# A change to a kernel

A Trainium2 kernel in raw Bass for eight cores. Each change is traced through the code before it is run; then its result is given, and at the end why.

## The inputs

From the reference program:

~~~python
D_MODEL = 2048
BATCH = 1
SEQ = 8192
DEPTH = 1
DEC_BATCH = 128
DEC_SEQ = 8
PAST_LEN = 8192
HEAD_DIM = 64
N_Q_HEADS = 16
N_KV_HEADS = 4
GROUP = N_Q_HEADS // N_KV_HEADS
ATTN_WIDTH = N_Q_HEADS * HEAD_DIM
KV_WIDTH = N_KV_HEADS * HEAD_DIM
WINDOW = 128
BLOCK = 128
CONV_CH = D_MODEL // 2
CONV_WIDTH = 31
D_FF = 256 * (-(-8 * D_MODEL // (3 * 256)))
ROPE_THETA = 10000.0
LN_EPS = 1e-5
ALPHA = (2 * DEPTH) ** 0.25
BETA = (8 * DEPTH) ** -0.25
ATTN_SCALE = HEAD_DIM ** -0.5
NEG = -1e30
N_IN = ATTN_WIDTH + 2 * KV_WIDTH + 2 * CONV_CH + 2 * D_MODEL
SPLITS = tuple(np.cumsum([ATTN_WIDTH, KV_WIDTH, KV_WIDTH, CONV_CH, CONV_CH, D_MODEL]).tolist())
def setup_inputs(seed: int = 0) -> dict:
    key = jax.random.key(seed)
    ks = jax.random.split(key, 26)
    nbuf = min(WINDOW, PAST_LEN)
    f32 = jnp.float32
    def nrm(k, shape, scale):
        return jax.random.normal(k, shape, f32) * scale
    return {
        "x_prompt": nrm(ks[0], (BATCH, SEQ, D_MODEL), 1.0),
        "x_sample": nrm(ks[1], (DEC_BATCH, DEC_SEQ, D_MODEL), 1.0),
        "c_prompt": nrm(ks[2], (BATCH, D_MODEL), 1.0),
        "c_sample": nrm(ks[3], (DEC_BATCH, D_MODEL), 1.0),
        "cache_k_win": nrm(ks[4], (DEPTH, DEC_BATCH, nbuf, N_KV_HEADS, HEAD_DIM), 1.0),
        "cache_v_win": nrm(ks[5], (DEPTH, DEC_BATCH, nbuf, N_KV_HEADS, HEAD_DIM), 1.0),
        "state_conv": nrm(ks[6], (DEPTH, DEC_BATCH, CONV_WIDTH - 1, CONV_CH), 0.5),
        "w_ada": nrm(ks[7], (DEPTH, D_MODEL, 6 * D_MODEL), 0.5 * D_MODEL ** -0.5),
        "b_ada": nrm(ks[8], (DEPTH, 6 * D_MODEL), 0.1),
        "w_in": nrm(ks[9], (DEPTH, D_MODEL, N_IN), D_MODEL ** -0.5),
        "attn_sinks": nrm(ks[10], (DEPTH, N_Q_HEADS), 0.5),
        "w_dw": nrm(ks[11], (DEPTH, CONV_WIDTH, CONV_CH), CONV_WIDTH ** -0.5),
        "b_dw": nrm(ks[12], (DEPTH, CONV_CH), 0.01),
        "cn_gain": 1.0 + nrm(ks[13], (DEPTH, CONV_CH), 0.01),
        "cn_bias": nrm(ks[14], (DEPTH, CONV_CH), 0.01),
        "w_br_attn": nrm(ks[15], (DEPTH, ATTN_WIDTH, D_MODEL), BETA * ATTN_WIDTH ** -0.5),
        "w_br_conv": nrm(ks[16], (DEPTH, CONV_CH, D_MODEL), BETA * CONV_CH ** -0.5),
        "w_out": nrm(ks[17], (DEPTH, D_MODEL, D_MODEL), BETA * D_MODEL ** -0.5),
        "ln1_gain": 1.0 + nrm(ks[18], (DEPTH, D_MODEL), 0.01),
        "ln1_bias": nrm(ks[19], (DEPTH, D_MODEL), 0.01),
        "w_ffn_gate": nrm(ks[20], (DEPTH, D_MODEL, D_FF), D_MODEL ** -0.5),
        "w_ffn_up": nrm(ks[21], (DEPTH, D_MODEL, D_FF), D_MODEL ** -0.5),
        "w_ffn_down": nrm(ks[22], (DEPTH, D_FF, D_MODEL), BETA * D_FF ** -0.5),
        "ln2_gain": 1.0 + nrm(ks[23], (DEPTH, D_MODEL), 0.01),
        "ln2_bias": nrm(ks[24], (DEPTH, D_MODEL), 0.01),
    }
~~~

## The kernel

This version passes the check below. Parts that the changes do not touch are left out, as marked.

~~~python
import numpy as np
from contextlib import ExitStack
import concourse.bass as bass
import concourse.mybir as mybir
from concourse.bass_utils import run_bass_kernel_spmd
F32 = mybir.dt.float32
BF16 = mybir.dt.bfloat16
AF = mybir.ActivationFunctionType
ALU = mybir.AluOpType
AX = mybir.AxisListType
D = 2048
NCORE = 8
ALPHA = 2.0 ** 0.25
EPS = 1e-5
# ... lines 15 to 21 stand in the diff
FT = [(0, 16), (16, 32), (32, 44)]
TILES = [8, 0, 1, 2, 3, 4, 5, 6, 7]
ALL = (0, 1, 2, 3, 4, 5, 6, 7)
ATT = [("s", n, 0) for n in range(4)] + [("p", b, i) for b in range(8) for i in range(4)]
NU = len(ATT)
def start_order():
    out, t = [], 0
    for k in range(16):
        out.append(("ada", k % 2, k // 2))
        while t < 10 and (t + 1) * 16 <= (k + 1) * 10:
# ... lines 32 to 49 stand in the diff
        out.append(("br", j))
        if j + 3 < 16:
            out.append(("gate", j + 3))
    return out
def ffn_units(th):
    lo, hi = FT[th]
    if th > 0:
        return [(j, c) for j in range(lo, hi) for c in range(3)]
    return [(0, 0), (0, 1), "T7", (1, 0), (1, 1), "T8", (0, 2), (1, 2)] + [(j, c) for j in range(2, hi) for c in range(3)]
# ... lines 59 to 65 stand in the diff
            out.append(("gate", j))
        elif j % 2 == 0:
            out.append(("brw", j // 2))
    out += [("wo", k) for k in range(5, 8)]
# ... lines 70 to 76 left out
class Flag:
    def __init__(self, sem, at):
        self.sem, self.at, self.n = sem, at, 0
    def up(self, ins, key=None):
        ins.then_inc(self.sem, 1)
        self.n += 1
        if key is not None:
            self.at[key] = self.n
    def note(self, key):
        self.at[key] = self.n
class Landed:
    def __init__(self, sem, at):
        self.sem, self.at, self.n = sem, at, 0
    def up(self, ins, key=None):
        ins.then_inc(self.sem, 16)
        self.n += 16
        if key is not None:
            self.at[key] = self.n
    def note(self, key):
        self.at[key] = self.n
class Lane:
    def __init__(self, e, flag, final):
        self.e, self.flag, self.final, self.seen = e, flag, final, {}
    def wait_ge(self, flag, key):
        value = flag.at[key] if self.final else flag.at.get(key, 0)
        if value > self.seen.get(id(flag), 0):
            self.seen[id(flag)] = value
            self.e.wait_ge(flag.sem, value)
# ... lines 105 to 107 left out
    def go(self, ins, key=None):
        self.flag.up(ins, key)
    def step(self, ins, key=None):
        if self.flag.n > 0:
            ins._wait_ge(self.flag.sem, self.flag.n)
        self.flag.up(ins, key)
def emit(nc, at, bank, final):
    def din(name, shape):
        return nc.dram_tensor(name, list(shape), F32, kind="ExternalInput").ap()
    def dout(name, shape):
        return nc.dram_tensor(name, list(shape), F32, kind="ExternalOutput").ap()
    def dtmp(name, shape):
        return nc.dram_tensor(name, list(shape), F32, kind="Internal").ap()
# ... lines 121 to 127 left out
    stconv = din("stconv", [16, 30, 1024])
    w1 = din("w1", [14, 128, 4096])
    wgt = din("wgt", [16, 128, 4096])
    wbr = din("wbr", [8, 128, 4096])
    wo = din("wo", [8, 128, 4096])
# ... lines 133 to 140 stand in the diff
    lngb = din("lngb", [4, D])
    ropec = din("ropec", [128, 1280])
    ropes = din("ropes", [128, 1280])
    flagd = din("flagd", [128, 1])
    identd = din("identd", [128, 128])
# ... lines 146 to 155 left out
    modD = dtmp("modD", [2, 17, D])
    x1D = dtmp("x1D", [9, 128, D])
    with ExitStack() as st:
        def flag(name):
            return Flag(st.enter_context(nc.semaphore(name)), at.setdefault(name, {}))
        def landed(name):
            return Landed(st.enter_context(nc.semaphore(name)), at.setdefault(name, {}))
        def place(name, shape, dt, off):
            return nc.alloc_sbuf_tensor_at(name, list(shape), dt, offset=off)
        pe_done, act_done, dve_done = flag("pe_done"), flag("act_done"), flag("dve_done")
        ring_in = [landed(f"ring{i}_in") for i in range(NRING)]
        wo_in = [landed(f"wo{i}_in") for i in range(5)]
        dx_in, du_in = landed("dx_in"), landed("du_in")
# ... lines 169 to 176 stand in the diff
        x1_out = [landed(f"x1_{i}_out") for i in range(3)]
        gs_in, gp_in, lng_in, g2_in, lng2_in = landed("gs_in"), landed("gp_in"), landed("lng_in"), landed("g2_in"), landed("lng2_in")
        xr_in = [landed(f"xr{t}_in") for t in range(9)]
        ps = [st.enter_context(nc.psum_tensor(f"ps{i}", [128, 512], F32)) for i in range(8)]
        M0 = 16512
        TAB = M0 + 12800
# ... lines 183 to 189 left out
        DG = RO + 10240
# ... lines 191 to 195 left out
        def small(name, shape, dt=F32):
            size = int(np.prod(shape[1:])) * (4 if dt == F32 else 2)
            t = place(name, shape, dt, cur[0])
            cur[0] += -(-size // 32) * 32
            assert cur[0] <= TAB
            return t
        identb = small("identb", [128, 128], BF16)
        onesf = small("onesf", [128, 128])
# ... lines 204 to 210 stand in the diff
        nsink = small("nsink", [128, 5, 4])
        flg = small("flg", [128, 1])
        eps_t = small("eps_t", [128, 1])
        stats = small("stats", [128, 4, 6])
        mv = small("mv", [128, 2])
        rstd0 = small("rstd0", [128, 2])
        nmr0 = small("nmr0", [128, 2])
# ... lines 218 to 225 stand in the diff
        uT = place("uT", [128, 16, 1280], BF16, UT)
        qT = place("qT", [128, 8, 1152], BF16, QO)
        gluT = place("gluT", [128, 8, 1056], BF16, GLU)
# ... lines 229 to 238 left out
        diag = place("diag", [128, 31, 128], BF16, DG)
# ... lines 240 to 242 left out
        P = [place(f"P{i}", [128, 4, 256], BF16, TM + 2048 * i) for i in range(2)]
        PT = place("PT", [128, 4, 2, 128], BF16, TM + 4096)
# ... lines 245 to 278 left out
        def pool_program(e):
            pool = Lane(e, None, final)
            def load(*key):
                n = SLOT[key]
                if n >= NRING:
                    pool.wait_ge(pe_done, ("ring", n - NRING))
# ... lines 285 to 296 left out
                elif kind == "gate":
                    src = wgt[key[1]]
                elif kind == "brw":
                    src = wbr[key[1]]
                elif kind == "wo":
                    src = wo[key[1]]
                elif kind == "gu":
                    src = w4[key[1]]
                elif kind == "dn":
                    src = w5[key[1] * 8 + key[2] * 2 + key[3]]
                else:
                    src = w5[16 + key[1]]
                ring_in[n % NRING].up(e.dma_start(out=ring[n % NRING][:], in_=src), n)
            ident_in.up(e.dma_start(out=identb[:], in_=identd), "ident")
            for key in ORDER:
# ... lines 312 to 326 left out
                if key == ("brw", 7):
                    pool.wait_ge(pe_done, ("gate", 15))
                    for k in range(3, 5):
                        wo_in[k].up(e.dma_start(out=woR[k][:], in_=wo[k]), "all")
                if key == ("gu", 36):
                    pool.wait_ge(pe_done, ("down", 1))
                    dx_in.up(e.dma_start(out=dxR[:], in_=w5[16]), "all")
            pool.wait_ge(pe_done, ("gu", 43))
            du_in.up(e.dma_start(out=duR[:], in_=w5[21]), "all")
# ... lines 336 to 342 stand in the diff
                    sp.wait_ge(xs_in[t % 2], t - 2)
                xs_in[t % 2].up(e.dma_start(out=xs[t % 2][:], in_=xin[t]), t)
                if t == 1:
                    const_in.up(e.dma_start(out=flg[:], in_=flagd))
# ... lines 347 to 359 stand in the diff
            sp.wait_ge(dve_done, "kf")
# ... lines 361 to 375 stand in the diff
            for t in range(8):
                gs_in.up(e.dma_start(out=g1s[t * 16:(t + 1) * 16, :], in_=modD[0, 1:17, :]), "all")
            lng_in.up(e.dma_start(out=gain1[:], in_=lngb[0:1, :].broadcast_to([128, D])))
            lng_in.up(e.dma_start(out=bias1[:], in_=lngb[1:2, :].broadcast_to([128, D])), "all")
            sp.wait_ge(pe_done, ("br", 15))
# ... lines 381 to 383 left out
            for p in range(9):
                sp.wait_ge(dve_done, ("x1", p))
                x1_out[p % 3].up(e.dma_start(out=x1D[TILES[p]], in_=XS[p % 3][:]), p)
                if p + 3 < 9:
                    sp.wait_ge(act_done, ("z1", p))
                    sp.wait_ge(x1_out[p % 3], p)
                    xres_in[p % 3].up(e.dma_start(out=XS[p % 3][:], in_=xin[TILES[p + 3] + 1]), p + 3)
            sp.wait_ge(act_done, ("z1", 8))
            sp.wait_ge(pe_done, ("T1", 8))
            for k in range(3):
                sp.wait_ge(x1_out[k], 6 + k)
            sp.wait_ge(pe_done, ("gu", 4))
# ... lines 396 to 398 left out
            for t in range(9):
                sp.wait_ge(pe_done, ("gu", 5 + t))
                xr_in[t].up(e.dma_start(out=XR[:, t, :], in_=x1D[t]), "all")
            sp.wait_ge(pe_done, ("gu", 20))
# ... lines 403 to 405 left out
            sp.wait_ge(du_in, "all")
            lng2_in.up(e.dma_start(out=gain2[:], in_=lngb[2:3, :].broadcast_to([128, D])))
            lng2_in.up(e.dma_start(out=bias2[:], in_=lngb[3:4, :].broadcast_to([128, D])), "all")
            for t in range(9):
                sp.wait_ge(dve_done, ("y", t))
                y_out.up(e.dma_start(out=y_main[t], in_=XR[:, t, :]), "all")
            sp.wait_ge(y_out, "all")
            sp.wait_ge(copy_out, "all")
            sp.wait_ge(kv_out, "all")
            sp.wait_ge(gf_out[0], 6)
            sp.wait_ge(gf_out[1], 7)
        def pe_program(e):
            pe = Lane(e, pe_done, final)
            cursor, holder = {}, {}
            def take(u, among=ALL):
# ... lines 421 to 423 left out
                if b in holder:
                    for reader in (act_done, dve_done):
                        if ("free", holder[b]) in reader.at:
                            pe.wait_ge(reader, ("free", holder[b]))
# ... lines 428 to 430 left out
            def slot(*key):
                n = SLOT[key]
                pe.wait_ge(ring_in[n % NRING], n)
                return ring[n % NRING]
            def release(*key):
                pe_done.note(("ring", SLOT[key]))
            def group(out, pairs, u=None):
                for i, (lhsT, rhs) in enumerate(pairs):
                    ins = e.matmul(out, lhsT=lhsT, rhs=rhs, start=(i == 0), stop=(i == len(pairs) - 1))
                if u is not None:
                    pe_done.up(ins, u)
            def ada_cols(v, b, among):
                r = slot("ada", v, b)[:].rearrange("p (k c) -> p k c", c=256)
                u = ("ada", v, b)
                p = ps[take(u, among)]
                for jj in range(2):
                    for kc in range(16):
# ... lines 448 to 459 stand in the diff
                    pv = ps[b][:].bitcast(BF16).rearrange("p (k c) -> p k c", c=128)
                    for k8 in range(8):
                        kc = half * 8 + k8
                        ins = e.transpose(out=pv[:, k8, :], in_=ztile[:, kc * 128:(kc + 1) * 128], identity=identb[:])
                    pe_done.up(ins, (*u, half))
                pe_done.note(u)
            pe.wait_ge(ident_in, "ident")
# ... lines 467 to 473 left out
            def proj(name, i, chunks, ws):
                r = slot(name, i) if i is not None else slot(name)
                rv = r[:].rearrange("p (k c) -> p k c", c=256)
                for c, (lo, hi) in enumerate(chunks):
                    for w in ws:
                        u = (name, i, c, w)
                        p = ps[take(u)]
                        for kc in range(16):
                            pe.wait_ge(dve_done, ("u", kc))
                            ins = e.matmul(p[:, 0:hi - lo], lhsT=rv[:, kc, w * 128:(w + 1) * 128], rhs=uT[:, kc, lo:hi],
# ... lines 484 to 531 left out
            def values(n):
# ... lines 533 to 535 left out
                pe.wait_ge(act_done, ("free", ("PT", n)))
                for h in range(4):
                    if kind == "p":
                        for kt in range(2):
                            ins = e.matmul(p[:, h * 64:(h + 1) * 64], lhsT=PT[:, h, kt, :], rhs=vb[:, b + kt, h * 64:(h + 1) * 64],
                                           start=(kt == 0), stop=(kt == 1))
                    else:
                        s = 4 * b + h
                        for g in range(4):
                            row = slice(32 * g, 32 * g + 32)
                            e.matmul(p[row, h * 64:(h + 1) * 64], lhsT=PT[:, h, 0, row], rhs=vcb[:, s, g * 64:(g + 1) * 64], start=True, stop=False)
                            ins = e.matmul(p[row, h * 64:(h + 1) * 64], lhsT=PT[:, h, 1, row], rhs=vb[:, 9, g * 64:(g + 1) * 64], start=False, stop=True)
                pe_done.up(ins, u)
            def turn_o(n):
                kind, b, i = ATT[n]
                u = ("OT", n)
                pv = ps[take(u, (5,))][:].bitcast(BF16)
                if kind == "p":
                    for gp in range(2):
                        ins = e.transpose(out=pv[:, gp * 128:(gp + 1) * 128], in_=Ob[:, gp * 128:(gp + 1) * 128], identity=identb[:])
                else:
                    for h in range(4):
                        for half in range(2):
                            ins = e.transpose(out=pv[half * 64:(half + 1) * 64, h * 128:(h + 1) * 128], in_=Ob[:, h * 64:(h + 1) * 64], identity=identb[:])
                pe_done.up(ins, u)
            def conv(i8, c, h):
                u = ("conv", i8, c)
                if h == 0:
                    p = ps[take(u, (6, 7))]
                else:
                    p = ps[bank[u]]
                pe.wait_ge(dve_done, ("diag", i8, h))
                npc = 384 if c < 2 else 256
                c0 = CH[c][0] - 126
                for w in range(16 * h, 31 if h else 16):
                    ins = e.matmul(p[:, 0:npc], lhsT=diag[:, w, :], rhs=gluT[:, i8, c0 + w:c0 + w + npc], start=(w == 0), stop=(w == 30),
                                   skip_group_check=True)
                    if c == 2:
# ... lines 574 to 585 stand in the diff
                    scores(n + 1)
                if n > 0:
                    pe.wait_ge(dve_done, ("free", ("O", n - 1)))
                    turn_o(n - 1)
# ... lines 590 to 597 stand in the diff
            pe.wait_ge(dve_done, ("free", ("O", NU - 1)))
            turn_o(NU - 1)
            for kind, j in gate_order():
                if kind == "gate":
# ... lines 602 to 615 left out
                else:
                    r = slot("brw", j // 2)[:].rearrange("p (j k c) -> p j k c", j=2, c=128)
                    pe.wait_ge(dve_done, ("free", ("OT", NU - 1)))
# ... lines 619 to 629 left out
            for p, t in enumerate(TILES):
                for n in range(4):
# ... lines 632 to 634 left out
                    for kc in range(16):
                        k = 2 * n + kc // 8
                        if k < 5:
                            pe.wait_ge(wo_in[k], "all")
# ... lines 639 to 647 left out
            for th in range(3):
# ... lines 649 to 664 left out
                if th < 2:
                    for n in range(4):
                        ra, rb = slot("dn", th, n, 0), slot("dn", th, n, 1)
                        for t in range(9):
                            u = ("dn", th, n, t)
                            pe.wait_ge(dve_done, ("hT", hi - 1, t // 3))
# ... lines 671 to 675 left out
                else:
                    def last(u, p, kcs, n, t):
                        for kc in kcs:
                            k = kc // 2
                            if k == 0:
                                pe.wait_ge(dx_in, "all")
                            elif k == 5:
                                pe.wait_ge(du_in, "all")
# ... lines 684 to 698 left out
        def act_program(e):
            act = Lane(e, act_done, final)
            def psum(u):
                act.wait_ge(pe_done, u)
                return ps[bank.get(u, 0)]
            act.wait_ge(const_in, "all")
            act.go(e.activation(out=csT[:].rearrange("p k c -> p (k c)"), in_=craw[:], func=AF.Silu), "silu")
            def z0(t):
# ... lines 707 to 709 left out
                if t >= 2:
                    act.wait_ge(pe_done, ("T0", t - 2))
# ... lines 712 to 738 left out
            def exps(n):
                m = n % 2
                act.wait_ge(dve_done, ("negm", n))
                for h in range(4):
                    p = ps[bank.get(("S", n, h), 0)]
                    act.go(e.activation(out=P[m][:, h, :], in_=p[:, 0:256], func=AF.Exp, bias=sx[:, m, 1, h:h + 1], scale=0.125,
                                        accum_out=sx[:, m, 3, h:h + 1]), ("free", ("S", n, h)))
# ... lines 746 to 752 stand in the diff
                    act.wait_ge(gf_out[1], 7)
                p = ps[bank.get(("conv", i8, c), 0)]
                act.go(e.activation(out=Y[:, i8, c, :], in_=p[:, 0:384], func=AF.Identity, bias=cvT[:, i8, 0:1], scale=1.0), ("free", ("conv", i8, c)))
                if k >= 2:
# ... lines 757 to 763 stand in the diff
                act.go(e.activation(out=PT[:].rearrange("p h k q -> p (h k q)"), in_=p[:].bitcast(BF16), func=AF.Copy), ("free", u))
                for i8, c in later:
                    conv(i8, c)
                later = [(a[0], a[1]) for kind, *a in PIECES[n] if kind == "conv" and a[2] == 1]
# ... lines 768 to 807 left out
            def turned1(p):
# ... lines 809 to 813 left out
                for k8 in range(8):
                    kc = 8 + k8
# ... lines 816 to 843 left out
        def dve_program(e):
            dve = Lane(e, dve_done, final)
            def psum(u):
                dve.wait_ge(pe_done, u)
# ... lines 848 to 850 left out
            dve.wait_ge(const_in, "all")
            dve.go(e.tensor_scalar(out=bT[:, 1, :], in0=bT[:, 1, :], scalar1=1.0, scalar2=None, op0=ALU.add))
            dve.go(e.tensor_scalar(out=bT[:, 3, :], in0=bT[:, 3, :], scalar1=1.0, scalar2=None, op0=ALU.add), "bT")
# ... lines 854 to 863 stand in the diff
                dve.go(e.tensor_copy(out=uT[:, 8:16, t * 128:(t + 1) * 128], in_=p[:].bitcast(BF16).rearrange("p (k c) -> p k c", c=128)), ("free", u))
            def stat(t):
                dve.wait_ge(xs_in[t % 2], t)
# ... lines 867 to 883 left out
            dve.wait_ge(act_done, ("free", ("T0", 9, 0)))
# ... lines 885 to 897 left out
                        dve.go(e.tensor_tensor(out=gluT[:, i8, lo - 96:hi - 96], in0=p[:, 0:hi - lo], in1=sgt[k % 2][:, 0:hi - lo], op=ALU.mult), ("free", u))
# ... lines 899 to 904 left out
                        dve.step(e.tensor_tensor(out=gf[i8 % 2][:], in0=p[:, 0:384], in1=sgt[k % 2][:, 0:384], op=ALU.mult), ("free", u))
# ... lines 906 to 908 left out
            dve.wait_ge(rope_in, "all")
            def rope(name, i, c, lo, hi, dst_a, dst_b, fp):
# ... lines 911 to 914 left out
                dve.go(e.tensor_tensor(out=rt[1][:, 0:n], in0=pa[:, 0:n], in1=rsin[:, lo:hi], op=ALU.mult), ("free", ua))
                pb = psum(ub)
                dve.go(e.tensor_tensor(out=rt[2][:, 0:n], in0=pb[:, 0:n], in1=rsin[:, lo:hi], op=ALU.mult))
                dve.go(e.tensor_tensor(out=rt[3][:, 0:n], in0=pb[:, 0:n], in1=rcos[:, lo:hi], op=ALU.mult), ("free", ub))
                dve.step(e.tensor_tensor(out=dst_a, in0=rt[0][:, 0:n], in1=rt[2][:, 0:n], op=ALU.subtract))
                dve.go(e.tensor_tensor(out=dst_b, in0=rt[3][:, 0:n], in1=rt[1][:, 0:n], op=ALU.add), ("rope", name, i, c))
                if fp:
                    dve.go(e.tensor_tensor(out=kf[:, 0, :], in0=rt[0][:, n - 256:n], in1=rt[2][:, n - 256:n], op=ALU.subtract))
# ... lines 923 to 931 stand in the diff
                                     in_=qT[:, :, 1024:1152].rearrange("p (i a) (t s) -> p a i t s", a=2, s=16)[:, ab, :, :, :]), "qs")
            def biggest(n):
                m = n % 2
                dve.wait_ge(pe_done, ("S", n))
# ... lines 936 to 953 left out
            def turned_o(n):
                kind, b, i = ATT[n]
                u = ("OT", n)
                pv = psum(u)[:].bitcast(BF16)
                if kind == "p":
                    dve.go(e.tensor_copy(out=qT[:, 2 * i:2 * i + 2, b * 128:(b + 1) * 128], in_=pv[:, 0:256].rearrange("p (g q) -> p g q", g=2)), ("free", u))
# ... lines 960 to 994 stand in the diff
                if n + 1 < NU:
                    biggest(n + 1)
                if n > 0:
                    turned_o(n - 1)
                for i8, c in older:
# ... lines 1000 to 1020 stand in the diff
                    recip(n + 1)
            norm(NU - 1)
            for i8, c in older + later:
                sums(i8, c)
# ... lines 1025 to 1028 left out
                dve.step(e.tensor_copy(out=cm[:, c, :], in_=pm[:, 0:384]), ("free", ("stat", c, 0)))
                dve.step(e.tensor_tensor(out=cr[:, c, :], in0=cm[:, c, :], in1=cm[:, c, :], op=ALU.mult))
                pq = psum(("stat", c, 1))
                dve.step(e.tensor_tensor(out=cr[:, c, :], in0=pq[:, 0:384], in1=cr[:, c, :], op=ALU.subtract), ("free", ("stat", c, 1)))
                dve_done.note(("cvar", c))
            for c in range(3):
                dve.wait_ge(act_done, ("croot", c))
                dve.go(e.reciprocal(out=cr[:, c, :], in_=cr[:, c, :]))
                for i8 in range(8):
                    dve.step(e.tensor_tensor(out=Y[:, i8, c, :], in0=Y[:, i8, c, :], in1=cm[:, c, :], op=ALU.subtract))
                    dve.step(e.tensor_tensor(out=Y[:, i8, c, :], in0=Y[:, i8, c, :], in1=cr[:, c, :], op=ALU.mult), ("cnorm", c, i8))
            dve.wait_ge(act_done, ("convT", 2, 7))
            for j in range(16):
                for c in range(3):
                    ua, uc = ("br", j, c, 0), ("br", j, c, 1)
                    pa = psum(ua)
                    dve.wait_ge(act_done, ("free", ("gate", j, 1, c)))
                    dve.step(e.tensor_tensor(out=tA[:], in0=pa[:, 0:384], in1=sg[j % 3][:, 0, c * 384:(c + 1) * 384], op=ALU.mult), ("free", ua))
                    pc = psum(uc)
                    dve.go(e.tensor_tensor(out=tB[:], in0=pc[:, 0:384], in1=sg[j % 3][:, 1, c * 384:(c + 1) * 384], op=ALU.mult), ("free", uc))
# ... lines 1049 to 1053 left out
                dve.step(e.tensor_tensor(out=tW[:], in0=p[:], in1=G[:, cs], op=ALU.mult), ("free", u))
                dve.fence()
                dve.go(e.scalar_tensor_tensor(out=X[:, cs], in0=X[:, cs], scalar=first, in1=tW[:], op0=ALU.mult, op1=ALU.add, accum_out=col), key)
            def mean(pp, src, nsrc, dst, key):
                if nsrc > 1:
                    dve.step(e.tensor_reduce(out=ln[:, pp, 4:5], in_=src, axis=AX.X, op=ALU.add))
                    src = ln[:, pp, 4:5]
# ... lines 1061 to 1068 left out
            def before1(p):
                pp = p % 2
                dve.wait_ge(act_done, ("var1", p))
                dve.wait_ge(lng_in, "all")
# ... lines 1073 to 1097 left out
            for p in range(9):
                t = TILES[p]
                dve.wait_ge(gs_in if t == 8 else gp_in, "all")
# ... lines 1101 to 1113 left out
            def mult(j, c):
                k = FIDX[(j, c)]
                u = ("gu", j, c, 1)
                dve.wait_ge(act_done, ("free", ("gu", j, c, 0)))
                p = psum(u)
                jj = j % 16
                dve.go(e.tensor_tensor(out=hT[:, jj, c * 384:(c + 1) * 384], in0=p[:, 0:384], in1=(tA if k % 2 == 0 else tB)[:], op=ALU.mult), ("free", u))
                dve_done.note(("hT*", k))
                dve_done.note(("hT", j, c))
            for th in range(3):
# ... lines 1124 to 1129 left out
                if th < 2:
                    if th == 0:
                        dve.wait_ge(g2_in, "all")
                    for n in range(4):
                        cs = slice(n * 512, (n + 1) * 512)
                        for t in range(9):
                            u = ("dn", th, n, t)
                            p = psum(u)
                            if th == 0:
                                dve.wait_ge(xr_in[t], "all")
                            dve.step(e.tensor_tensor(out=tW[:], in0=p[:], in1=(g2s if t == 8 else g2p)[:, cs], op=ALU.mult), ("free", u))
# ... lines 1141 to 1145 left out
            def after(t):
                pp = t % 2
                dve.wait_ge(act_done, ("var3", t))
                dve.wait_ge(lng2_in, "all")
# ... lines 1150 to 1165 left out
    at, bank = {}, {}
# ... lines 1167 to 1184 left out
def kernel(x_prompt, x_sample, c_prompt, c_sample, cache_k_win, cache_v_win, state_conv,
# ... lines 1186 to 1197 left out
    w1 = np.stack([_tile_w(w_in0[:, cols], 256)[0] for cols in glu + [ks, np.arange(1280, 1536)] + qs])
    wgt = np.stack([_tile_w(w_in0[:, np.concatenate([3584 + np.arange(j * 128, (j + 1) * 128), 5632 + np.arange(j * 128, (j + 1) * 128)])], 256)[0]
                    for j in range(16)])
    rows = np.concatenate([((2 * gp + x) * 4 + i) * 64 + head for i in range(4) for gp in range(2) for x in range(2)])
    wba, wbc = f(w_br_attn)[0][rows], f(w_br_conv)[0]
    wbr = np.stack([_tile_units([m[:, j * 128:(j + 1) * 128] for j in (2 * p, 2 * p + 1) for m in (wba, wbc)]) for p in range(8)])
    wo = f(w_out)[0].reshape(2, 8, 128, 4, 512).transpose(3, 0, 2, 1, 4).reshape(8, 128, 4096)
    wg, wu = f(w_ffn_gate)[0], f(w_ffn_up)[0]
    w4 = np.stack([_tile_units([wg[:, j * 128:(j + 1) * 128], wu[:, j * 128:(j + 1) * 128]]) for j in range(44)])
    wd = f(w_ffn_down)[0].reshape(44, 128, D)
    w5 = np.concatenate([wd[0:32].reshape(2, 2, 8, 128, 4, 512).transpose(0, 4, 1, 3, 2, 5).reshape(16, 128, 4096),
# ... lines 1209 to 1216 stand in the diff
    sinkd = np.concatenate([sinkp, sinks], axis=1).reshape(128, 20)
    wdwd = f(w_dw)[0].reshape(31, 8, 128).transpose(2, 1, 0).reshape(128, 248)
    cvd = np.stack([f(b_dw)[0], f(cn_gain)[0], f(cn_bias)[0]]).reshape(3, 8, 128).transpose(2, 1, 0).reshape(128, 24)
    lngb = np.stack([f(ln1_gain)[0], f(ln1_bias)[0], f(ln2_gain)[0], f(ln2_bias)[0]])
    identd = np.eye(128, dtype=np.float32)
# ... lines 1222 to 1233 left out
    for c in range(NCORE):
# ... lines 1235 to 1238 left out
        pos = np.concatenate([c * 1024 - 128 + np.arange(1152), 8192 + np.arange(128) // 16])
        ang = pos.astype(np.float32)[None, :] * inv[np.arange(128) % 32][:, None]
        maskd = np.concatenate([m_prev, m_own, m_none if c == 0 else m_prev, m_own], axis=1)
        m = dict(xin=xin, cT=cvec.reshape(17, 16, 128).transpose(2, 1, 0).reshape(128, 272), kcTd=halves(ck),
# ... lines 1243 to 1249 stand in the diff
    if "nc" not in _CACHE:
        _CACHE["nc"] = build_nc()
    res = run_bass_kernel_spmd(_CACHE["nc"], in_maps, core_ids=list(range(NCORE)))
# ... lines 1253 to 1267 left out
    return tuple(np.ascontiguousarray(a).astype(np.float32) for a in out)
~~~

## The check

Each version is built for the chip and then run in the instruction-level simulator with its race detector on. The run must end, and the outputs must be finite and agree with the reference within bounds. A version can fail by a data race, a semaphore race, a deadlock, NaN or inf, wrong values, a read of memory that it has not written, or a refusal by the build. The simulator fills memory that was never written with NaN and refuses most reads of bytes that still belong to an earlier tile.

## Change 1, to the kernel above

~~~diff
--- before.py
+++ after.py
@@ -15,7 +15,6 @@
 NEG = -1e30
 RT2048 = 2048.0 ** 0.5
 NRING = 4
-NBSL = 5
 CH = [(128, 512), (512, 896), (896, 1280)]
 GCH = [(96, 512), (512, 896), (896, 1280)]
 KCH = [(0, 512), (512, 896), (896, 1280)]
@@ -32,18 +31,27 @@
             out.append(("T", t))
             t += 1
     return out
+CORD = (1, 2, 0, 3, 4, 5, 6, 7)
 def pieces():
-    late = [("ada", 2, b) for b in range(8)] + [("ada", v, b) for b in range(8) for v in (3, 4)] + [("ada", 5, b) for b in range(8)]
-    conv = [("conv", i8, c, h) for i8 in range(8) for c in range(3) for h in range(2)]
-    steps = [late[2 * n:2 * n + 2] for n in range(4)]
-    late = late[8:]
-    mixed = []
-    for k in range(24):
-        mixed += [conv[2 * k], conv[2 * k + 1], late[k]]
+    def rows(v):
+        out = []
+        for b in range(8):
+            out.append(("ada", v, b))
+            if b > 1 and b % 2 == 0:
+                out.append(("row", v, b // 2 - 1))
+        return out + [("row", v, 3)]
+    late = rows(2) + [("ada", v, b) for b in range(8) for v in (3, 4)] + rows(5)
+    conv = [("conv", i8, c, h) for i8 in CORD for c in range(3) for h in range(2)]
+    steps = [late[0:2], conv[0:2]]
+    late, conv = late[2:], conv[2:]
+    for n in (3, 3, 2, 2):
+        steps.append(conv[:n] + late[:2])
+        late, conv = late[2:], conv[n:]
+    nl, nc = len(late), len(conv)
     for n in range(32):
-        steps.append(mixed[72 * n // 32:72 * (n + 1) // 32])
+        steps.append(conv[nc * n // 32:nc * (n + 1) // 32] + late[nl * n // 32:nl * (n + 1) // 32])
     return steps
-PIECES = pieces()
+PRE_A, PRE_B, *PIECES = pieces()
 def gate_order():
     out = [("gate", 0), ("gate", 1), ("gate", 2)]
     for j in range(16):
@@ -59,7 +67,7 @@
 def ring_order():
     out = [("ada", v, b) for kind, v, b in [x for x in start_order() if x[0] == "ada"]]
     out += [("glu", i) for i in range(8)] + [("k",), ("v",)] + [("q", i) for i in range(4)]
-    for step in PIECES:
+    for step in [PRE_A, PRE_B] + PIECES:
         out += [p for p in step if p[0] == "ada"]
     for kind, j in gate_order():
         if kind == "gate":
@@ -133,8 +141,7 @@
     w4 = din("w4", [44, 128, 4096])
     w5 = din("w5", [22, 128, 4096])
     wa = din("wa", [48, 128, 4096])
-    badaT = din("badaT", [128, 64])
-    badar = din("badar", [2, D])
+    badaT = din("badaT", [128, 96])
     sinkd = din("sinkd", [128, 20])
     wdwd = din("wdwd", [128, 8 * 31])
     cvd = din("cvd", [128, 24])
@@ -169,8 +176,7 @@
         const_in, ident_in, mask_in, rope_in = landed("const_in"), landed("ident_in"), landed("mask_in"), landed("rope_in")
         state_in, cache_in = landed("state_in"), landed("cache_in")
         xs_in = [landed(f"xs{i}_in") for i in range(2)]
-        bsl_in = [landed(f"bsl{i}_in") for i in range(NBSL)]
-        row_out = [landed(f"row{i}_out") for i in range(2)]
+        row_out = landed("row_out")
         gf_out = [landed(f"gf{i}_out") for i in range(2)]
         kv_out, copy_out, y_out = landed("kv_out"), landed("copy_out"), landed("y_out")
         xres_in = [landed(f"xres{i}_in") for i in range(3)]
@@ -204,7 +210,9 @@
         csT = small("csT", [128, 16, 17], BF16)
         mod1 = small("mod1", [128, 2, 16, 17])
         mod2 = small("mod2", [128, 2, 16, 17])
-        bT = small("bT", [128, 4, 16])
+        mod3 = small("mod3", [128, 2, 16, 17])
+        bT = small("bT", [128, 6, 16])
+        identf = small("identf", [128, 128])
         wdwT = small("wdwT", [128, 8, 31])
         cvT = small("cvT", [128, 8, 3])
         sink = small("sink", [128, 5, 4])
@@ -218,8 +226,7 @@
         sx = small("sx", [128, 2, 6, 4])
         rs = small("rs", [128, 2, 4])
         ln = small("ln", [128, 2, 12])
-        rowsb = [small(f"rowsb{i}", [17, 256]) for i in range(2)]
-        bsl = [small(f"bsl{i}", [17, 256]) for i in range(2)] + [place(f"bsl{i}", [17, 256], F32, TAB + 1024 * (i - 2)) for i in range(2, NBSL)]
+        rowq = place("rowq", [17, 512], F32, TAB)
         tA = place("tA", [128, 384], F32, TAB)
         tB = place("tB", [128, 384], F32, TAB + 1536)
         tW = place("tW", [128, 512], F32, TAB)
@@ -336,7 +343,7 @@
         def sp_program(e):
             sp = Lane(e, None, final)
             const_in.up(e.dma_start(out=craw[:], in_=cT))
-            const_in.up(e.dma_start(out=bT[:], in_=badaT.rearrange("p (v c) -> p v c", v=4)))
+            const_in.up(e.dma_start(out=bT[:], in_=badaT.rearrange("p (v c) -> p v c", v=6)))
             for t in range(10):
                 if t >= 2:
                     sp.wait_ge(act_done, ("z", t - 2))
@@ -347,13 +354,9 @@
                     const_in.up(e.dma_start(out=wdwT[:], in_=wdwd.rearrange("p (i w) -> p i w", w=31)))
                     const_in.up(e.dma_start(out=cvT[:], in_=cvd.rearrange("p (i w) -> p i w", w=3)))
                     const_in.up(e.dma_start(out=sink[:], in_=sinkd.rearrange("p (i w) -> p i w", w=4)), "all")
+            rope_in.up(e.dma_start(out=identf[:], in_=identd))
             rope_in.up(e.dma_start(out=rcos[:], in_=ropec))
             rope_in.up(e.dma_start(out=rsin[:], in_=ropes), "all")
-            def bias_slice(k):
-                c0 = (k % 8) * 256
-                bsl_in[k % NBSL].up(e.dma_start(out=bsl[k % NBSL][:], in_=badar[k // 8:k // 8 + 1, c0:c0 + 256].broadcast_to([17, 256])), k)
-            for k in range(NBSL):
-                bias_slice(k)
             for i8 in range(8):
                 sp.wait_ge(dve_done, ("gf", i8))
                 gf_out[i8 % 2].up(e.dma_start(out=cnew[i8], in_=gf[i8 % 2][:, 226:384]), i8)
@@ -361,15 +364,11 @@
             kv_out.up(e.dma_start(out=knew, in_=kf[:]))
             sp.wait_ge(act_done, "vf")
             kv_out.up(e.dma_start(out=vnew, in_=vf[:]), "all")
-            for k in range(NBSL, 16 + NBSL):
-                sp.wait_ge(dve_done, ("row", k - NBSL))
-                c0 = ((k - NBSL) % 8) * 256
-                row_out[(k - NBSL) % 2].up(e.dma_start(out=modD[(k - NBSL) // 8, :, c0:c0 + 256], in_=rowsb[(k - NBSL) % 2][:]), k - NBSL)
-                if k < 16:
-                    sp.wait_ge(bsl_in[k % NBSL], k - NBSL)
-                    bias_slice(k)
-            for k in range(2):
-                sp.wait_ge(row_out[k], 14 + k)
+            for g in range(2):
+                for q in range(4):
+                    sp.wait_ge(dve_done, ("row", g, q))
+                    row_out.up(e.dma_start(out=modD[g, :, q * 512:(q + 1) * 512], in_=rowq[:]), (g, q))
+            sp.wait_ge(row_out, (1, 3))
             sp.wait_ge(act_done, ("convT", 2, 7))
             xres_in[0].up(e.dma_start(out=XS[0][:], in_=xin[9]), 0)
             sp.wait_ge(pe_done, ("gate", 15))
@@ -448,12 +447,14 @@
                         ins = e.matmul(p[:, jj * 32:jj * 32 + 17], lhsT=r[:, kc, jj * 128:(jj + 1) * 128], rhs=csT[:, kc, :], start=(kc == 0), stop=(kc == 15))
                 pe_done.up(ins, u)
                 release("ada", v, b)
-            def ada_rows(v, b, among):
-                r = slot("ada", v, b)[:].rearrange("p (k c) -> p k c", c=256)
-                u = ("ada", v, b)
+            def gate_row(v, q, among):
+                u = ("row", v, q)
                 p = ps[take(u, among)]
-                group(p[0:17, 0:256], [(csT[:, kc, :], r[:, kc, :]) for kc in range(16)], u)
-                release("ada", v, b)
+                for b in (2 * q, 2 * q + 1):
+                    pe.wait_ge(dve_done, ("free", ("ada", v, b)))
+                for k in range(4):
+                    ins = e.matmul(p[0:17, k * 128:(k + 1) * 128], lhsT=mod3[:, v // 4, 4 * q + k, :], rhs=identf[:], start=True, stop=True)
+                pe_done.up(ins, u)
             def turn(u, ztile):
                 for half in range(2):
                     b = take((*u, half))
@@ -574,12 +575,17 @@
                         ins = e.matmul(p[:, 256:384], lhsT=diag[:, w, :], rhs=gs[:, i8, w * 16:w * 16 + 128], start=False, stop=(w == 30),
                                        skip_group_check=True)
                 pe_done.up(ins, (*u, h))
+            for v, b in [a[1:] for a in PRE_A]:
+                ada_cols(v, b, (4,))
+            pe.wait_ge(rope_in, "all")
             pe.wait_ge(mask_in, "all")
             pe.wait_ge(cache_in, "all")
             pe.wait_ge(state_in, "all")
             pe.wait_ge(act_done, ("v", 9))
             pe.wait_ge(dve_done, "qs")
             scores(0)
+            for i8, c, h in [a[1:] for a in PRE_B]:
+                conv(i8, c, h)
             for n in range(NU):
                 turn_p(n)
                 if n + 1 < NU:
@@ -590,8 +596,8 @@
                 for kind, *a in PIECES[n]:
                     if kind == "conv":
                         conv(*a)
-                    elif a[0] in (2, 5):
-                        ada_rows(*a, (4,))
+                    elif kind == "row":
+                        gate_row(*a, (4,))
                     else:
                         ada_cols(*a, (4,))
                 values(n)
@@ -746,7 +752,7 @@
                 act_done.note(("exp", n))
                 act.go(e.activation(out=sx[:, m, 4, :], in_=sx[:, m, 2, :], func=AF.Exp), ("esk", n))
             def conv(i8, c):
-                k = 3 * i8 + c
+                k = 3 * CORD.index(i8) + c
                 act.wait_ge(pe_done, ("conv", i8, c, 1))
                 if k == 0:
                     act.wait_ge(gf_out[0], 6)
@@ -757,7 +763,7 @@
                     act.wait_ge(dve_done, ("sum", k - 2))
                 act.step(e.activation(out=sq[k % 2][:], in_=Y[:, i8, c, :], func=AF.Square), ("sq", k))
             exps(0)
-            later = []
+            later = [(a[0], a[1]) for kind, *a in PRE_B if a[2] == 1]
             for n in range(NU):
                 u = ("PT", n)
                 p = psum(u)
@@ -854,10 +860,10 @@
             dve.go(e.tensor_scalar(out=nsink[:], in0=sink[:], scalar1=-1.0, scalar2=None, op0=ALU.mult))
             def ada_cols(v, b):
                 u = ("ada", v, b)
-                dst, src = (mod1, v) if v < 2 else (mod2, v - 3)
+                dst, src, row = {0: (mod1, 0, 0), 1: (mod1, 1, 1), 2: (mod3, 0, 4), 3: (mod2, 0, 2), 4: (mod2, 1, 3), 5: (mod3, 1, 5)}[v]
                 p = psum(u)
                 dve.go(e.tensor_tensor(out=dst[:, src, 2 * b:2 * b + 2, :], in0=p[:, 0:64].rearrange("p (j c) -> p j c", j=2)[:, :, 0:17],
-                                       in1=bT[:, 2 * (v > 1) + src, 2 * b:2 * b + 2].unsqueeze(2).to_broadcast([128, 2, 17]), op=ALU.add), ("free", u))
+                                       in1=bT[:, row, 2 * b:2 * b + 2].unsqueeze(2).to_broadcast([128, 2, 17]), op=ALU.add), ("free", u))
             def turned0(t):
                 u = ("T0", t, 1)
                 p = psum(u)
@@ -923,9 +929,21 @@
                     dve.go(e.tensor_tensor(out=kf[:, 1, :], in0=rt[3][:, n - 256:n], in1=rt[1][:, n - 256:n], op=ALU.add), "kf")
             for c, (lo, hi) in enumerate(KCH):
                 rope("k", None, c, lo, hi, kT[:, 0, lo:hi], kT[:, 1, lo:hi], c == 2)
+            def diagonal(i8, h):
+                lo, hi = (0, 16) if h == 0 else (16, 31)
+                at = CORD.index(i8)
+                if at > 0:
+                    dve.wait_ge(pe_done, ("conv", CORD[at - 1], 2, h))
+                dve.go(e.tensor_tensor(out=diag[:, lo:hi, :], in0=identb[:].unsqueeze(1).to_broadcast([128, hi - lo, 128]),
+                                       in1=wdwT[:, i8, lo:hi].unsqueeze(2).to_broadcast([128, hi - lo, 128]), op=ALU.mult), ("diag", i8, h))
             for i in range(4):
                 for c, (lo, hi) in enumerate(CH):
                     rope("q", i, c, lo, hi, qT[:, 2 * i, lo - 128:hi - 128], qT[:, 2 * i + 1, lo - 128:hi - 128], False)
+                if i == 1:
+                    dve.wait_ge(ident_in, "ident")
+                    dve.wait_ge(kv_out, "all")
+                if 1 <= i < 3:
+                    diagonal(CORD[0], i - 1)
             dve.fence()
             for ab in range(2):
                 dve.go(e.tensor_copy(out=qs[:, ab, :, :].rearrange("p s (i t) -> p i t s", i=4),
@@ -960,35 +978,25 @@
                 else:
                     dst = qT[:, :, 1024:1152].rearrange("p (i g) (t s) -> p g i t s", g=2, s=16)
                     src = pv[:, 0:512].rearrange("p (h g x i t) -> p h g x i t", h=4, g=2, x=2, i=4)
-                    for h in range(4):
-                        for x in range(2):
-                            half = slice(64 * x, 64 * x + 64)
-                            for g in range(2):
-                                dve.go(e.tensor_copy(out=dst[half, g, :, :, 4 * b + h], in_=src[half, h, g, x, :, :]), ("free", u))
+                    for x in range(2):
+                        half = slice(64 * x, 64 * x + 64)
+                        for g in range(2):
+                            dve.go(e.tensor_copy(out=dst[half, g, :, :, 4 * b:4 * b + 4].rearrange("p i t h -> p h i t"), in_=src[half, :, g, x, :, :]), ("free", u))
             def sums(i8, c):
-                k = 3 * i8 + c
+                k = 3 * CORD.index(i8) + c
                 dve.wait_ge(act_done, ("sq", k))
-                if i8 == 0:
+                if k < 3:
                     dve.step(e.tensor_copy(out=ysum[:, c, :], in_=Y[:, i8, c, :]))
                     dve.go(e.tensor_copy(out=ysq[:, c, :], in_=sq[k % 2][:]), ("sum", k))
                 else:
                     dve.step(e.tensor_tensor(out=ysum[:, c, :], in0=ysum[:, c, :], in1=Y[:, i8, c, :], op=ALU.add))
                     dve.go(e.tensor_tensor(out=ysq[:, c, :], in0=ysq[:, c, :], in1=sq[k % 2][:], op=ALU.add), ("sum", k))
-            def diagonal(i8, h):
-                lo, hi = (0, 16) if h == 0 else (16, 31)
-                if i8 > 0:
-                    dve.wait_ge(pe_done, ("conv", i8 - 1, 2, h))
-                dve.go(e.tensor_tensor(out=diag[:, lo:hi, :], in0=identb[:].unsqueeze(1).to_broadcast([128, hi - lo, 128]),
-                                       in1=wdwT[:, i8, lo:hi].unsqueeze(2).to_broadcast([128, hi - lo, 128]), op=ALU.mult), ("diag", i8, h))
             dve.wait_ge(mask_in, "all")
-            dve.wait_ge(ident_in, "ident")
+            for v, b in [a[1:] for a in PRE_A]:
+                ada_cols(v, b)
             biggest(0)
             recip(0)
-            dve.wait_ge(kv_out, "all")
-            diagonal(0, 0)
-            diagonal(0, 1)
-            older, later = [], []
-            rows = 0
+            older, later = [], [(a[0], a[1]) for kind, *a in PRE_B if a[2] == 1]
             for n in range(NU):
                 if n > 0:
                     norm(n - 1)
@@ -1000,21 +1008,20 @@
                     sums(i8, c)
                 older, later = later, []
                 for kind, *a in PIECES[n]:
-                    if kind == "ada" and a[0] in (2, 5):
-                        u = ("ada", *a)
-                        dve.wait_ge(bsl_in[rows % NBSL], rows)
-                        if rows >= 2:
-                            dve.wait_ge(row_out[rows % 2], rows - 2)
+                    if kind == "row":
+                        u = ("row", *a)
+                        g, q = a[0] // 4, a[1]
+                        if g + q > 0:
+                            dve.wait_ge(row_out, (g, q - 1) if q > 0 else (0, 3))
                         p = psum(u)
-                        dve.go(e.tensor_tensor(out=rowsb[rows % 2][:], in0=p[0:17, 0:256], in1=bsl[rows % NBSL][:], op=ALU.add), ("free", u))
-                        dve_done.note(("row", rows))
-                        rows += 1
+                        dve.go(e.tensor_copy(out=rowq[:], in_=p[0:17, :]), ("free", u))
+                        dve_done.note(("row", g, q))
                     elif kind == "ada":
                         ada_cols(*a)
                     elif kind == "conv":
                         i8, c, h = a
-                        if c == 2 and i8 < 7:
-                            diagonal(i8 + 1, h)
+                        if c == 2 and i8 != CORD[-1]:
+                            diagonal(CORD[CORD.index(i8) + 1], h)
                         if h == 1:
                             later.append((i8, c))
                 if n + 1 < NU:
@@ -1209,8 +1216,7 @@
                          wd[32:44].reshape(6, 2, 128, D).transpose(0, 2, 1, 3).reshape(6, 128, 4096)])
     wa = _tile_w(f(w_ada)[0], 256)
     ba = f(b_ada)[0].reshape(6, D)
-    badaT = ba[[0, 1, 3, 4]].reshape(4, 16, 128).transpose(2, 0, 1).reshape(128, 64)
-    badar = ba[[2, 5]]
+    badaT = ba[[0, 1, 3, 4, 2, 5]].reshape(6, 16, 128).transpose(2, 0, 1).reshape(128, 96)
     sk = f(attn_sinks)[0].reshape(4, 4)
     sinkp = np.broadcast_to(sk.T[None], (128, 4, 4))
     sinks = np.broadcast_to(np.repeat(sk.reshape(16), 8)[:, None, None], (128, 1, 4))
@@ -1243,7 +1249,7 @@
                  vcd=cv.reshape(16, 128, 256).transpose(1, 0, 2).reshape(128, -1),
                  stTd=stc.reshape(16, 30, 8, 128).transpose(3, 2, 1, 0).reshape(128, 8, 480),
                  cachek=ck.reshape(16, 128, 256), cachev=cv.reshape(16, 128, 256), stconv=stc,
-                 w1=w1, wgt=wgt, wbr=wbr, wo=wo, w4=w4, w5=w5, wa=wa, badaT=badaT, badar=badar, sinkd=sinkd, wdwd=wdwd, cvd=cvd, lngb=lngb,
+                 w1=w1, wgt=wgt, wbr=wbr, wo=wo, w4=w4, w5=w5, wa=wa, badaT=badaT, sinkd=sinkd, wdwd=wdwd, cvd=cvd, lngb=lngb,
                  ropec=np.cos(ang), ropes=np.sin(ang), flagd=np.full((128, 1), 0.0 if c == 0 else 1.0), identd=identd,
                  maskd=maskd, mscd=mscd, msnd=msnd)
         in_maps.append({k: np.ascontiguousarray(v, dtype=np.float32) for k, v in m.items()})
~~~

### Trace

1. Diff in order.
 - `NBSL`, `bsl`, `bsl_in`, `badar` and `rowsb` go.
 - `pieces()` gains `CORD`, `("row", v, q)` items, `PRE_A` and `PRE_B`; the ring order prepends them.
 - `badaT`/`bT` grow from 4 to 6 rows.
 - `row_out` becomes one `Landed`.
 - `mod3`, `identf` and `rowq` (at TAB) are new.
 - SP loads `identf` under `rope_in` and sends eight row DMAs.
 - PE: `gate_row` replaces `ada_rows`, plus a prologue.
 - ACT: conv counter and `later` follow `CORD`.
 - DVE: `ada_cols` map, early `diagonal`, merged copies in `turned_o`, `sums`, `rowq` copy.
 - Host: `badaT` order.

2. Space under `assert cur[0] <= TAB`, where TAB is M0 + 12800. Bytes: identb 256, onesf 512, csT 544, mod1, mod2 and mod3 2176 each, bT 384, identf 512, wdwT 992, cvT 96, sink and nsink 96 each, flg and eps_t 64, stats 96, mv, rstd0 and nmr0 96, sx 192, rs 32, ln 96. The total is 10592, so the assert holds.

3. Is the new gate arithmetic right? For v=2 the DVE map is `(mod3, 0, 4)`, and row 4 of the new `badaT` is `ba[2]`; v=5 uses row 5, `ba[5]`. `mod3[:, v // 4, 4 * q + k, :]` gives index 0 for v=2 and 1 for v=5. Chunks 4q to 4q+3 come from b = 2q and 2q+1, the two that PE waits for. The output is mod3 transposed, [17,128], for k=0..3, filling 512 fp32, one bank. Each matmul has `start=True`; the Trainium skill's PSUM page says that clears bits and not data, and no group accumulates further. The result holds. `identf` is fp32 loaded from fp32, and PE waits `rope_in` ("all", 48) before any row.

4. Does the item order starve a row? `rows(2)` is ada 0,1,2, row 0, ada 3,4, row 1, ada 5,6, row 2, ada 7, row 3. Row 3 sits right behind ada 7 in the list, and both use bank 4. PE waits for DVE's `("free", ("ada", v, 7))`; DVE meets ada before row in the same list. Ahead of its pieces DVE needs scores(n+1) and turn_o(n-1), which PE issues before its pieces. No cycle there.

5. Prologue. PE issues ada (2,0) and (2,1) into bank 4; the second waits for DVE's read of the first. DVE gets there after rope, diagonal and `"qs"`, none of which needs the second matmul. At i=1 DVE waits `kv_out` "all", which needs `"kf"` (k rope, already past) and `"vf"` (v, earlier in the ring order than q). The eight `gf` sends precede it on SP and come from glu. It opens.

6. Conv banks 6 and 7. (1,0) goes to one, (1,1) to the other in step 0, then (1,2,0) needs ACT's release of (1,0). ACT's initial `later` is [(1,0)] and it runs after the PT(0) copy, whose turn_p(0) precedes PE's pieces. Step 1 holds (1,2,1), (2,0,0), (2,0,1), and (2,0) needs (1,1), which ACT handles after PT(1). In ACT's iteration 2, k=3 waits sum 1; DVE runs that in iteration 2 after `biggest(3)`, whose scores PE issues before its own pieces. The last steps have at most two halves each, so one finished conv. The chain drains.

7. Diagonal. For `CORD[0]`=1, both halves are written at i=1 and i=2; later ones wait for `("conv", CORD[at - 1], 2, h)`, the last reader of that half. `sums` initialises at k<3, that is i8=1, before any add. Whether `diag` at DG overlaps the `rt` scratch still used by rope at i=2,3 rests on left-out lines; nothing is claimed from it.

8. `turned_o`: destination `4 * b:4 * b + 4` rearranged to p h i t against source h, i, t at fixed g, x. Shapes are [64,4,4,8] on both sides, and h maps to column 4b+h as before. The values are the same, with three free dimensions.

9. `rowq` handshake. DVE copies PSUM [17,512] into `rowq` and notes `("row", g, q)`; SP waits for it and starts the DMA to `modD`. Before (0,1) DVE waits `row_out` (0,0) = 16; before (1,0), (0,3) = 64; before (1,3), (1,2) = 112. Each rewrite within the loop waits for the full landing of the previous DMA, and only one DMA is in flight on the semaphore. That part holds.

10. What about the read by the last DMA, (1,3), reaching 128? `rowq = place("rowq", [17, 512], F32, TAB)` covers 2048 bytes at TAB on partitions 0 to 16. `tA` is at TAB too, 1536 bytes; `tB` starts at TAB + 1536, so it shares 512 bytes. The old TAB tenants `bsl[2..4]` were read only by DVE itself, while `rowsb`, which the DMA read, lay in its own bytes. The new arrangement puts a DMA source under `tA`. The next question is what DVE waits for before it writes `tA`.

11. After the attention loop DVE executes norm, sums, stat copies, `croot` and cnorm, `act_done ("convT", 2, 7)`, then in branch j=0: `pe_done` for the br group, `act_done ("free", ("gate", 0, 1, 0))`, then `tensor_tensor(out=tA[:], ...)`. None names `row_out`. The DVE waits on it end at (1,2) = 112.

12. Can the order be indirect? `row_out` changed from a list to one object, so every use must stand in the diff: SP's `up`, SP's wait for (1,3), and the DVE wait above. Only SP learns of 128. What SP signals afterwards is `xres_in`, `gs_in`, `lng_in` and later loads and stores. The printed consumers of these, `lng_in` and `gs_in`/`gp_in`, stand in the norm section after branch j=15, and SP issues them only after gates or `("br", 15)`. SP itself waits for `("convT", 2, 7)`, but nothing printed goes back from SP to PE, ACT or DVE before branch 0. Printed pool waits are on `pe_done`. No chain from (1,3) to the `tA` write appears.

13. The skill's DMA page says a DMA's completion is known only from its full semaphore count. The time gap is long, since the last row is in step 31 and cnorm follows, so the bytes would probably be right; the two accesses are still unordered.

14. Weighing: arithmetic, space, bank handshakes and progress close. The DMA read of `rowq` for (1,3) against DVE's write of `tA` is open on every schedule, as no wait relates them. The forecast is a data race reported at the first branch product; the residual doubt lies in left-out waits.

Verdict before the run: it fails with a data race (chance of passing: 21 in 100).

### Result

The version failed with a data race.

~~~text
RaceCondition: Single-core race (core 0)
WRITE(tA_65) without proper synchronization with prior op READ(rowq_64) that updates row_out to 128, but this WRITE only waited on row_out >= 112. The prior op is SDMA packets on HWDGE queue of SP (qSPDynamicHW) engines 0 (#36 on engine 0).
Prior Instruction I-665 :  SP DMACopy out=[dt.float32@modD_set+36352:[[2048, 17], [1, 512]]] in=[dt.float32@rowq_64_set:[[512, 17], [1, 512]]] queue=qSPDynamicHW mode=Copy oob_is_err=True cce_op=AluOpType.bypass single_packet=False ant_dge_precooked=True  update:S[row_out]+=16
Current Instruction I-18841 : DVE TensorTensor wait:S[dve_done]>=827 out=[dt.float32@tA_65_set:[[384, 128], [1, 384]]] in=[dt.float32@ps4_set:[[512, 128], [1, 384]], dt.bfloat16@sg0_110_set:[[2304, 128], [1, 384]]] op=AluOpType.mult  update:S[dve_done]++1
~~~

## Trying a fix

Steps 10 to 12 found this fault. I-665 is SP's DMA for key (1, 3), which reads rowq_64 and raises row_out to 128. I-18841 is DVE's first tA_65 write, with only 112 seen. DVE must wait for 128 before branch 0, which also covers tB and tW.

~~~diff
--- before.py
+++ after.py
@@ -1046,4 +1046,5 @@
                     dve.step(e.tensor_tensor(out=Y[:, i8, c, :], in0=Y[:, i8, c, :], in1=cr[:, c, :], op=ALU.mult), ("cnorm", c, i8))
             dve.wait_ge(act_done, ("convT", 2, 7))
+            dve.wait_ge(row_out, (1, 3))
             for j in range(16):
                 for c in range(3):
~~~

The key (1, 3) stands for 128, the full landing of all eight row DMAs, so the last read of rowq is over before tA is written. SP issues that DMA after DVE's own ("row", 1, 3), which lies inside the attention loop, so no cycle arises and no space is used. The remaining doubt is a fault behind the race, in values or in left-out lines of the later phases; that risk looks small. Chance of passing: 88 in 100.

The patched version passed the check.

The run confirms the order: with one wait added, the check meets no further fault (the patched version was not run on a chip). The patch cures the fault and gives up only the freedom of DVE's part of branch 0 to start before the last row has landed.

"DVE must wait for 128" is too strong. `rowq` in bytes of its own would do too: 2048 more make 12640 of 12800, if `cur[0]` starts at M0. No run tested that.

## Why change 1 failed

The deciding rule is from the Trainium skill's page on DMA: only the full semaphore count shows that all of a DMA's data has landed, and here nothing else shows DVE that the read of the source is over. Before the change the DMA source `rowsb` had bytes of its own, and the `bsl` tiles at TAB were read by DVE itself.

On a chip. The order is missing there too, and a late read would put `tA` data into `modD`. The normalisation between makes that unlikely; not run.

The trace in hindsight. Steps 10 to 12 decided it.

Step 13 is false in "the last row is in step 31": `PIECES` has 4 + 32 = 36 entries, so the last row is in `PIECES[35]`; 31 is only the index of `range(32)`. The point it serves, a long gap, is unharmed.

The 10592 bytes of step 2 recount correctly, though where `cur[0]` starts is left out. Step 7 left the `diag` and `rt` overlap open on left-out lines. The patched version passed with one added wait, which closes that doubt for the simulator, along with the prologue and the conv banks.

To carry over. When a buffer that a DMA reads is moved onto bytes reused later, check that the first later writer is ordered after the last DMA's full count, by its own wait or through another engine that waited for it, not just that each rewrite in the loop waits for the one before it.
